# A change to a kernel

A Trainium2 kernel in raw Bass. Each change is traced through the code before it is run; then its result is given, and at the end why.

## The inputs

From the reference program:

~~~python
D_MODEL = 1024
BATCH = 1
SEQ = 256
DEPTH = 2
DEC_BATCH = 1
DEC_SEQ = 32
PAST_LEN = 128
CHUNK = 64
EPS = 1e-6
ROPE_THETA = 10000.0
NEG = -1e30
A_HEADS = 8
A_KV_HEADS = 2
A_GROUP = A_HEADS // A_KV_HEADS
A_HEAD_DIM = 64
WINDOW = 128
WIN_CHUNKS = WINDOW // CHUNK
A_SCALE = A_HEAD_DIM ** -0.5
B_HEADS = 8
B_NOPE = 64
B_ROPE = 32
B_V = 64
B_QK = B_NOPE + B_ROPE
Q_LORA = 256
KV_LORA = 128
B_SCALE = B_QK ** -0.5
Q_BLOCK = 128
MIX_WIDTH = A_HEADS * A_HEAD_DIM + B_HEADS * B_V
S0 = A_HEADS * A_HEAD_DIM
S1 = S0 + A_KV_HEADS * A_HEAD_DIM
S2 = S1 + A_KV_HEADS * A_HEAD_DIM
S3 = S2 + Q_LORA
S4 = S3 + KV_LORA
IN_WIDTH = S4 + B_ROPE
D_FF = 2816
N_EXPERTS = 8
TOP_K = 2
N_DENSE = (DEPTH + 1) // 2
N_MOE = DEPTH // 2
kernel_name = 'hybrid_swa_sink_mla_streaming_step'
~~~

The reference program's inputs, by name, type and shape:

~~~text
x_prompt: float32 [1, 256, 1024]
x_sample: float32 [1, 32, 1024]
cache_swa_k: float32 [2, 1, 128, 2, 64]
cache_swa_v: float32 [2, 1, 128, 2, 64]
cache_mla_ckv: float32 [2, 1, 128, 128]
cache_mla_krope: float32 [2, 1, 128, 32]
ln_attn: float32 [2, 1024]
w_in: float32 [2, 1024, 1184]
a_q_norm: float32 [2, 64]
a_k_norm: float32 [2, 64]
a_sinks: float32 [2, 8]
b_cq_norm: float32 [2, 256]
b_w_uq: float32 [2, 256, 768]
b_ckv_norm: float32 [2, 128]
b_w_ukv: float32 [2, 128, 1024]
b_qn_norm: float32 [2, 64]
b_qr_norm: float32 [2, 32]
b_kn_norm: float32 [2, 64]
b_kr_norm: float32 [2, 32]
w_o: float32 [2, 1024, 1024]
ln_ffn: float32 [2, 1024]
ffn_w_gate: float32 [1, 1024, 2816]
ffn_w_up: float32 [1, 1024, 2816]
ffn_w_down: float32 [1, 2816, 1024]
moe_router: float32 [1, 1024, 8]
moe_w_gate: float32 [1, 8, 1024, 2816]
moe_w_up: float32 [1, 8, 1024, 2816]
moe_w_down: float32 [1, 8, 2816, 1024]
~~~

## The kernel

This version passes the check below. Parts that the changes do not touch are left out, as marked.

~~~python
from contextlib import ExitStack
import concourse.bass as bass
from concourse import mybir
F32 = mybir.dt.float32
F32R = mybir.dt.float32r
I32 = mybir.dt.int32
U32 = mybir.dt.uint32
ALU = mybir.AluOpType
ACT = mybir.ActivationFunctionType
AX_X = mybir.AxisListType.X
P = 128
D = 1024
KD = D // P
SEQ, DEC = 256, 32
TOK = SEQ + DEC
ROWS = [P, P, DEC]
TOFF = [0, P, 2 * P]
CHUNK, WINDOW = 64, 128
HEADS, KVH, HD = 8, 2, 64
GRP = HEADS // KVH
NOPE, ROPE, VD, QK = 64, 32, 64, 96
# ... lines 22 to 24 left out
IN_W = S4 + ROPE
DFF = 2816
FT = DFF // P
# ... lines 28 to 32 left out
KOFF = [0, 128, 256, 384]
# ... lines 34 to 36 left out
KEYS_OF = [(0, 1), (0, 2), (2, 4)]
GRAN = DEC
MAIN = P // GRAN - 1
SLOTS = MAIN * GRAN
ROUNDS = (TOK + SLOTS - 1) // SLOTS
NJ = NE * ROUNDS
CW = 1024
# ... lines 44 to 51 stand in the diff
DW = 2 * P
DCH = DFF // DW
RING = 6
DENSE_PAIRS = 3
MOE_RING = 12
SLOT_W = 2048
ABSENT = 1000.0
CONST = {}
_at = 0
for _name, _w in (("ident", P), ("upper", P), ("ones", P), ("iota", P), ("c64", 2 * HD), ("s64", 2 * HD),
# ... lines 62 to 140 left out
DENSE = [(m, i) for i in range(DCH) for m in ("gate", "up")] + [("down", c, g) for c in range(2) for g in range(6)]
# ... lines 142 to 151 left out
def expert_plan():
    order = []
    for c in range(CHUNKS + 1):
        if c == 2:
            order += [("down", 0, h) for h in range(4)]
        if c < CHUNKS:
            order += [(m, c, h) for m in ("gate", "up") for h in range(4)]
    return order + [("down", c, h) for c in (1, 2) for h in range(4)]
def ffn_jobs():
    jobs = [(m, i) for i in range(DCH) for m in ("gate", "up")]
# ... lines 162 to 165 left out
def build(nc, a, out, consts):
# ... lines 167 to 176 left out
    before = {}
# ... lines 178 to 191 left out
    place.update({key: ("bank", n) for b in BANKED for n, key in enumerate(b)})
# ... lines 193 to 200 left out
    with ExitStack() as ctx:
        def sb(name, shape, dt=F32):
            return ctx.enter_context(nc.sbuf_tensor(name, shape, dt))
        def sem(name):
            return ctx.enter_context(nc.semaphore(name))
# ... lines 206 to 238 left out
        XN, HT = 0, 3 * D
# ... lines 240 to 254 left out
        carve = Carve(PHASE)
# ... lines 256 to 285 left out
        carve = Carve(PHASE + 2 * SLOT_W * DENSE_PAIRS)
# ... lines 287 to 292 left out
        xg = at("xg", HT, [P, KD, SLOTS])
# ... lines 294 to 297 left out
        carve = Carve(PHASE + 16384, 64)
        cnt = carve("cnt", 16)
        pick = carve("pick", 3, SLOTS, dt=F32R)
        next_gate = carve("next_gate", 3)
        slot_gate = carve("slot_gate", 1)
        next_row = carve("next_row", 1, dt=U32)
# ... lines 304 to 311 stand in the diff
        carve = Carve(PHASE + 24320, 64)
        xT1 = carve("xT1", KD, P)
        ln_wide = yT[:, :, :, :].rearrange("p a b c -> p (a b c)")[:, 0:D]
        route = Carve(attention_end)
        assert route.at >= carve.at
        everything = route("routing", 640 - 16)
        lg, mx8, idf, oh1, oh2, goh, gtmp = (everything[:, 32 * i:32 * i + 3 * NE].rearrange("p (t e) -> p t e", t=3) for i in range(7))
        both = everything[:, 96:160].rearrange("p (j x) -> p j x", j=2)
        dlt = everything[:, 224:236].rearrange("p (t x) -> p t x", t=3)
        gate, possel = (everything[:, c0:c0 + 3 * (NJ + 1)].rearrange("p (t x) -> p t x", t=3) for c0 in (240, 320))
# ... lines 322 to 326 left out
        ps = ctx.enter_context(nc.psum_tensor("ps", [P, 8, 512], F32))
# ... lines 328 to 340 left out
        unit_used = sem("unit_used")
# ... lines 342 to 392 left out
        table_out = sem("table_out")
# ... lines 394 to 404 left out
        xg_high = sem("xg_high")
# ... lines 406 to 408 left out
        row_halves = sem("row_halves")
        xn_high = sem("xn_high")
        xn_split = sem("xn_split")
        gathered = sem("gathered")
        rows_out = sem("rows_out")
        xgT_half = sem("xgT_half")
# ... lines 415 to 423 stand in the diff
        row_split = sem("row_split")
        sums_in = sem("sums_in")
        sel_ready = sem("sel_ready")
        y_half = sem("y_half")
        y_high = sem("y_high")
        y_low = sem("y_low")
# ... lines 430 to 440 left out
        def found(key):
# ... lines 442 to 444 left out
            if family == "bank":
                return bank_full, bank_out, key[3], n + 1, key[3], 1
            return ffn_full, ffn_out, n % 4, n // 4 + 1, 2 * (n % 4), 2
        def pair(key, rows=P):
            *_, b, n = found(key)
            return ps[0:rows, b:b + n, :].rearrange("p a b -> p (a b)")
        def slot(key, n, w):
            s = slot_of[key]
            return ring[:, s, 0:n * w].rearrange("p (n w) -> p n w", n=n)
        def w_ukv(l, half):
            key, at_ = ((("in", l, 2, 0), KD * (IN_W - 1024)), (("uq", l), 2 * HEADS * QK))[half]
# ... lines 456 to 473 stand in the diff
        def wait_out(eng, key):
            _, emptied, i, n, *_ = found(key)
            eng.wait_ge(emptied[i], n)
        def wait_room(eng, key):
            _, emptied, i, n, *_ = found(key)
            if n > 1:
# ... lines 480 to 504 left out
        for n, key in enumerate(DENSE):
            if key[0] != "down":
# ... lines 507 to 519 left out
        def dense_size(key):
            return SLOT_W if key[0] != "down" or key[2] < 5 else SLOT_W // 2
# ... lines 522 to 528 left out
        def _(sp):
            for t in TILES:
                src = a["x_sample"][0] if t == 2 else a["x_prompt"][0, t * P:(t + 1) * P, :]
                sp.dma_start(xres[0:ROWS[t], t, :], src).then_inc(loaded_x[t], 16)
            def source(key):
# ... lines 534 to 540 left out
                if kind in ("gate", "up"):
# ... lines 542 to 560 left out
            for key in plan:
# ... lines 562 to 575 left out
                else:
                    src, n, w = source(key)
                    sp.dma_start(slot(key, n, w), src).then_inc(w_ready[slot_of[key]], 16)
# ... lines 579 to 581 left out
            def load_unit(u, e):
                kind, c, h = EXPERT[u]
                if kind != "down":
                    n, wd = 2, WIDTH[c]
                    src = a["moe_w_" + kind][0, bass.ds(e, 1)].rearrange("o (k p) n -> p (o k) n", p=P)[:, 2 * h:2 * h + 2, CW * c:CW * c + wd]
                else:
                    n, wd = KUNIT[c][h], D
                    k0 = CW // P * c + sum(KUNIT[c][0:h])
                    src = a["moe_w_down"][0].rearrange("e (k p) n -> p (e k) n", p=P)[:, bass.ds(e * FT + k0, n), :]
                sp.dma_start(unit_at(u)[:, 0:n * wd].rearrange("p (n w) -> p n w", n=n), src).then_inc(unit_in[u % MOE_RING], 16)
# ... lines 592 to 620 left out
        def _(pool):
# ... lines 622 to 637 left out
            for l in range(DEPTH):
# ... lines 639 to 668 left out
                def rope_part(i):
# ... lines 670 to 678 left out
                    dst = qkb[0:r, i % 2, :].rearrange("p (h w) -> p h w", h=HEADS)
                    pool.tensor_copy(dst[:, :, NOPE:QK], bh(own, HEADS)).then_inc(rope_ready, 1)
# ... lines 681 to 712 left out
                pool.tensor_tensor(tick[:, i:i + 1], C("ident")[:, 0:1], C("ident")[:, 0:1], ALU.mult)
# ... lines 714 to 720 left out
            pool.wait_ge(table_out, 1)
# ... lines 722 to 727 left out
            with pool.Fori(0, last) as j:
                pool.wait_ge(table_out, j + 2)
# ... lines 730 to 751 left out
        def _(act):
# ... lines 753 to 758 left out
            def split_hi(src, n, hi, size):
                A(hi[:, 0:size], src[:, 0:size], ACT.Copy).then_inc(hi_ready, 1)
# ... lines 761 to 789 left out
            for l in range(DEPTH):
                for step in ACT_ORDER[l]:
# ... lines 792 to 851 left out
                    elif kind == "tqbe":
# ... lines 853 to 855 left out
                        v = ps[:, 1, 0:3 * P].rearrange("p (i c) -> p i c", c=P)
                        A(ckvT[:, k0:k0 + P], v[:, 2, :], ACT.Copy)
                        A(cqT[:, :, TOFF[t]:TOFF[t] + P], v[:, 0:2, :], ACT.Copy).then_inc(latent_out, 1)
                    elif kind == "isq":
# ... lines 860 to 869 left out
                        else:
# ... lines 871 to 873 left out
                            A(vb[0:r, t, :].rearrange("p (h c) -> p h c", h=HEADS), kv[:, :, NOPE:NOPE + VD], ACT.Copy).then_inc(vb_ready, 1)
# ... lines 875 to 882 left out
                    elif kind == "tie":
# ... lines 884 to 888 left out
                        dst = qTb[0:QK, :, TOFF[t]:TOFF[t] + r] if what == "q" else kTb[0:QK, :, KOFF[t]:KOFF[t] + r]
                        if what == "q":
                            act.wait_ge(gain_set, 1)
                            free(A(dst, v, ACT.Copy, scale=gain_q[0:QK, l:l + 1]), ("titem", l, i))
                        else:
                            free(A(dst, v, ACT.Copy), ("titem", l, i))
                    elif kind == "e":
# ... lines 896 to 899 left out
                        if t == 2:
                            n, w = KVH, P + DEC
                            src = pair(("s", l, g))
                        else:
                            n, w = (HEADS, P) if t == 0 else (4, 2 * P)
                            src = sp_[:, b, :]
                        if typ == "a":
                            A(es[:, g % 4, 0:n], dsk[:, g % 4, 0:n], ACT.Exp)
                        for h in range(n):
                            c0 = 512 * h if t == 2 else w * h
                            ins = A(sp_[:, b, w * h:w * h + w], src[:, c0:c0 + w], ACT.Exp, bias=nb[:, g % 4, h:h + 1],
# ... lines 911 to 915 left out
                    elif kind == "pe":
# ... lines 917 to 922 left out
                        if t < 2:
                            free(A(pT[:, b, :], pair(key), ACT.Copy), key)
                        else:
                            v = pair(key).rearrange("p (g k c) -> p g k c", g=4, k=2)[:, 0:KVH]
                            dst = pT[:, b, :].rearrange("p (g k c) -> p g k c", g=4, k=2)[:, 0:KVH]
                            A(dst[:, :, 0, :], v[:, :, 0, :], ACT.Copy)
                            free(A(dst[0:DEC, :, 1, :], v[0:DEC, :, 1, :], ACT.Copy), key)
                    elif kind == "oe":
# ... lines 931 to 934 left out
                        free(A(hT[:, k0:k0 + n, TOFF[t]:TOFF[t] + P], pair(key)[:, 0:P * n].rearrange("p (k c) -> p k c", k=n), ACT.Copy), key)
                    elif kind == "toe":
# ... lines 937 to 939 left out
                        free(A(hT[:, :, TOFF[t]:TOFF[t] + ROWS[t]], v, ACT.Copy), ("to", l, t))
                    elif kind == "th":
# ... lines 942 to 944 left out
                        if t == 1:
                            for k0 in (0, 4):
# ... lines 947 to 950 left out
                                A(hT_hi[:, k0:k0 + 4, P:2 * P], hT[:, k0:k0 + 4, P:2 * P], ACT.Copy).then_inc(tok_hi, 1)
                            continue
                        wait_out(act, ("hf", 0, t))
                        A(hT_hi[:, :, TOFF[t]:TOFF[t] + ROWS[t]], hT[:, :, TOFF[t]:TOFF[t] + ROWS[t]], ACT.Copy).then_inc(tok_hi, 1)
                    elif kind == "xh":
# ... lines 956 to 959 left out
                        A(xn_hi[0:r, t, :], xn[0:r, t, :], ACT.Copy).then_inc(xn_high, 1)
# ... lines 961 to 979 left out
                if l == 0:
                    def activations(i):
                        b = i % 2
                        wait_full(act, ("gate", i))
                        if i >= 2:
                            wait_out(act, ("up", i - 2))
                        g = pair(("gate", i)).rearrange("p (f c) -> p f c", f=2)[:, :, 0:TOK]
                        free(A(sg[:, b, :, :], g, ACT.Silu), ("gate", i))
                    def act_high(i):
                        wait_out(act, ("up", i))
                        A(aT_hi[:, 2 * i:2 * i + 2, :], aa[:, i % 2, :, :], ACT.Copy).then_inc(dense_hi, 1)
                    def down_out(c):
                        for h in range(2):
# ... lines 993 to 996 left out
                            free(A(yT[:, h, :, :], v, ACT.Copy), ("dn", c, h))
                    for n in range(DENSE_PAIRS, ND):
# ... lines 999 to 1002 left out
                        if n == DENSE.index(("down", 0, 5)) + DENSE_PAIRS:
# ... lines 1004 to 1008 left out
            A(xn_hi[:, 1, 0:512], xn[:, 1, 0:512], ACT.Copy).then_inc(xn_high, 1)
# ... lines 1010 to 1012 left out
            A(xn_hi[:, 1, 512:D], xn[:, 1, 512:D], ACT.Copy).then_inc(xn_high, 1)
            act.dma_start(xs_rows[TOFF[1]:TOFF[1] + P, :], xn[:, 1, :]).then_inc(scaled_saved, 16)
            A(warm[:, 1:2], warm[:, 0:1], ACT.Copy).then_inc(y_taken, 1)
            for half in range(2):
                act.wait_ge(gathered, half + 1)
                A(xr[0:SLOTS, 512 * half:512 * half + 512], ps[0:SLOTS, 4 + half, :], ACT.Copy).then_inc(rows_out, 1)
            def tokens_first_half(count, b):
                A(xg[:, 0:4, :], ps[:, b, :].rearrange("p (k c) -> p k c", c=P)[:, :, 0:SLOTS], ACT.Copy).then_inc(xg_high, 1)
            act.wait_ge(xgT_half, 1)
            tokens_first_half(1, 2)
            act.wait_ge(plan_ready, 1)
            more = act.value_load(nround[0:1, 0:1], min_val=0, max_val=ROUNDS - 1)
            def expert(j, final):
                A(warm[:, 0:1], warm[:, 0:1], ACT.Silu)
                def silu(c):
# ... lines 1028 to 1039 stand in the diff
                    for g in range(MAIN):
                        ins = A(y_out[GRAN * g:GRAN * g + GRAN, D_LANE:D], wide(6)[SLOTS:P, D_TAIL * g:D_TAIL * g + D_TAIL], ACT.Copy)
                    ins.then_inc(y_tail, 1)
                    A(y_out[0:SLOTS, 0:D_LANE], wide(6)[0:SLOTS, 0:D_LANE], ACT.Copy, scale=slot_gate[0:SLOTS, 0:1])
                    act.wait_ge(y_tail, j + 1)
                    A(y_out[0:SLOTS, D_LANE:D], y_out[0:SLOTS, D_LANE:D], ACT.Copy, scale=slot_gate[0:SLOTS, 0:1]).then_inc(y_taken, 1)
                def last_output():
                    act.wait_ge(row_moved, j + 1)
                    act.wait_ge(y_half, 1)
                    A(y_hi[0:SLOTS, 0:512], ps[0:SLOTS, 6, :], ACT.Copy, scale=slot_gate[0:SLOTS, 0:1]).then_inc(y_high, 1)
                    for g in range(MAIN):
                        if D_TAIL * (g + 1) > 512:
                            act.wait_ge(y_half, 2)
                        ins = A(y_out[GRAN * g:GRAN * g + GRAN, D_LANE:D], wide(6)[SLOTS:P, D_TAIL * g:D_TAIL * g + D_TAIL], ACT.Copy)
                    ins.then_inc(y_tail, 1)
                    A(y_hi[0:SLOTS, 512:D_LANE], ps[0:SLOTS, 7, 0:D_LANE - 512], ACT.Copy, scale=slot_gate[0:SLOTS, 0:1]).then_inc(y_high, 1)
# ... lines 1056 to 1069 stand in the diff
                    output()
            last = act.snap(more * NE + (NE - 1))
            with act.Fori(0, last) as j:
                expert(j, False)
            expert(last, True)
        @block.vector
        def _(dve):
# ... lines 1077 to 1085 left out
            def split_lo(src, n_done, hi, lo, size):
                dve.wait_ge(hi_ready, n_done)
                V.tensor_tensor(lo[:, 0:size], src[:, 0:size], hi[:, 0:size].bitcast(F32), ALU.subtract).then_inc(lo_ready, 1)
# ... lines 1089 to 1127 left out
            def rotate(dst, src, name, l, t, heads, t1, t2, perm=False):
                rc, rsn, w = rot[name]
                r, cls, hw = ROWS[t], min(t, 1), w // 2
                x = src.rearrange("p (h w) -> p h w", h=heads) if len(src.shape) == 2 else src
# ... lines 1132 to 1136 left out
                if perm:
                    u = u.rearrange("p (g i) w -> p g i w", g=KVH)
                    v = v.rearrange("p (g i) w -> p g i w", g=KVH)
                    dst = dst.rearrange("p (i g w) -> p g i w", g=KVH, i=GRP)
                    for g in range(KVH):
                        ins = V.tensor_tensor(dst[:, g], u[:, g], v[:, g], ALU.add)
                    return ins
                return V.tensor_tensor(dst, u, v, ALU.add)
# ... lines 1145 to 1150 left out
            def expert_tables():
# ... lines 1152 to 1157 left out
                link(V.tensor_tensor(prow, C("ident"), C("iota"), ALU.mult))
# ... lines 1159 to 1177 left out
            for l in range(DEPTH):
                for step in DVE_ORDER[l]:
# ... lines 1180 to 1186 left out
                    elif kind == "ln":
                        dve.wait_ge(ln_done, 1)
                        V.tensor_copy(ln_cols[:, :], ps[:, 0, 0:4 * KD]).then_inc(ln_evac, 1)
# ... lines 1190 to 1286 left out
                    elif kind == "i2":
# ... lines 1288 to 1296 left out
                        dst = qkb[0:r, i % 2, :].rearrange("p (h w) -> p h w", h=HEADS)
                        if what == "q":
# ... lines 1299 to 1303 left out
                            rotate(dst[:, :, NOPE:QK], rt0[0:r, :], "b_qr_norm", l, t, HEADS, tmp2[:, 0:256], tmp2[:, 256:512]).then_inc(item_ready, 1)
                        else:
                            dve.wait_ge(vb_ready, [n for n, (k_, _) in enumerate(ITEMS) if k_ == "k"].index(i) + 1 + KEYS * l)
                            x = v.rearrange("p (h w) -> p h w", h=HEADS)
                            free(V.tensor_tensor(dst[:, :, 0:NOPE], x[:, :, 0:NOPE], bc(rsi[0:r, 0:8], NOPE), ALU.mult), ("item", l, i))
                    elif kind == "sm":
# ... lines 1310 to 1321 left out
                        else:
                            n, w = (HEADS, P) if t == 0 else (4, 2 * P)
                            src = pair(key).rearrange("p (h c) -> p h c", h=n)
                            dst = sp_[:, b, :].rearrange("p (h c) -> p h c", h=n)
                            free(V.tensor_tensor(dst, src, bh(C("mask0" if t == 0 else "mask1" + typ), n), ALU.add), key)
                            wait_out(dve, key)
                            link(V.reduce_max(mx[:, g % 4, 0:n], dst, AX_X))
# ... lines 1329 to 1396 left out
                if l == 0:
                    dense_lo_part(2)
                    def activations(i):
# ... lines 1400 to 1402 left out
                        wait_out(dve, ("gate", i))
# ... lines 1404 to 1410 left out
                    for n in range(DENSE_PAIRS, ND):
# ... lines 1412 to 1415 left out
                        if n == DENSE.index(("down", 0, 5)) + DENSE_PAIRS:
# ... lines 1417 to 1430 left out
            def row_of(marks_, rows_):
                V.scalar_tensor_tensor(out=next_row[0:SLOTS, :], in0=marks_, scalar=pcol[0:SLOTS, 1:2], in1=rows_,
                                       op0=ALU.add, op1=ALU.max).then_inc(table_out, 1)
# ... lines 1434 to 1446 left out
            def picks(col):
                V.tensor_copy(tag[:, :, 0:1], gate[:, :, col])
                picked(col)
            def table(count):
                dve.wait_ge(table_full, count)
                V.tensor_copy(next_gate[0:SLOTS, :], ps[0:SLOTS, 4, 0:3]).then_inc(gate_out, 1)
                dve.wait_ge(gate_out, count)
                row_of(next_gate[0:SLOTS, 2:3], next_gate[0:SLOTS, 1:2])
            def tokens_second_half(b):
                V.tensor_copy(xg[:, 4:8, :], ps[:, b, :].rearrange("p (k c) -> p k c", c=P)[:, :, 0:SLOTS]).then_inc(xg_ready, 1)
# ... lines 1457 to 1463 left out
            for q in range(ROUNDS):
                ins = V.tensor_tensor(gate[:, :, NE * q:NE * q + NE], goh[:, :, :], gtmp[:, :, :], ALU.add)
# ... lines 1466 to 1468 left out
            dve.wait_ge(table_full, 1)
            V.tensor_copy(next_gate[0:SLOTS, :], ps[0:SLOTS, 7, 0:3]).then_inc(gate_out, 1)
            dve.wait_ge(gate_out, 1)
            row_of(next_gate[0:SLOTS, 2:3], next_gate[0:SLOTS, 1:2])
            dve.wait_ge(plan_ready, 1)
            more = dve.value_load(nround[0:1, 0:1], min_val=0, max_val=ROUNDS - 1)
            def expert(j, final):
# ... lines 1476 to 1501 stand in the diff
            expert(last, True)
            def result_low(n, src, c):
                dve.wait_ge(y_high, n)
                V.scalar_tensor_tensor(out=y_lo[0:SLOTS, c], in0=src, scalar=slot_gate[0:SLOTS, 0:1], in1=y_hi[0:SLOTS, c].bitcast(F32),
                                       op0=ALU.mult, op1=ALU.subtract).then_inc(y_low, 1)
            def result_rows(half):
                c = slice(512 * half, 512 * half + 512)
                dve.wait_ge(rows_full, 2 * half + 1)
                V.tensor_tensor(xres[:, 0:2, c], xres[:, 0:2, c], ps[:, 2 * half:2 * half + 2, :], ALU.add).then_inc(rows_summed, 1)
                dve.wait_ge(rows_full, 2 * half + 2)
                V.tensor_tensor(xres[0:DEC, 2, c], xres[0:DEC, 2, c], ps[0:DEC, 4 + half, :], ALU.add).then_inc(rows_summed, 1)
            result_low(1, ps[0:SLOTS, 6, :], slice(0, 512))
            result_low(2, ps[0:SLOTS, 7, 0:D_LANE - 512], slice(512, D_LANE))
# ... lines 1515 to 1519 left out
        def _(pe):
            mm_ = nc.tensor.matmul
            tr = nc.tensor.transpose
# ... lines 1523 to 1528 left out
            for _ in range(3):
                mm_(ps[:, 1, 0:2 * P], hT[:, 0, 0:P], hT[:, 0, 0:2 * P], start=True, stop=True)
            pe.wait_ge(loaded_i, 16)
            pe.wait_ge(loaded_ln, 32)
            ident = C("ident")
            tr(ps[:, 0, 0:4 * KD], ln_rows[0:4 * KD, :], ident[0:4 * KD, 0:4 * KD]).then_inc(ln_done, 1)
            def busy(v, n, w=2 * P):
                for _ in range(n):
                    mm_(v[:, 0:w], ident, cst[:, 0:w], start=True, stop=True)
            def route(out, rows_T, k, start, stop):
                return mm_(out[:, 0:8 * NE].rearrange("p (c e) -> p c e", c=8), rows_T, bh(wr[:, k, :], 8), start=start, stop=stop)
            def turn(key, src, rows):
                v = pair(key)
                for k in range(KD):
                    ins = tr(v[:, k * P:k * P + rows], src[0:rows, k * P:(k + 1) * P], ident[0:rows, 0:rows])
                full(ins, key)
            def turn_back(key, src_T, src):
                wait_room(pe, key)
                wait_out(pe, src)
                v = pair(key)
                for t in range(3):
                    ins = tr(v[0:ROWS[t], t * P:(t + 1) * P], src_T[:, TOFF[t]:TOFF[t] + ROWS[t]], ident)
                full(ins, key)
            for l in range(DEPTH):
                for step in PE_ORDER[l]:
                    kind, *which = step
                    if step in WAITING[l] and kind in ("p", "o", "s"):
                        wait_out(pe, ("za", l, 1, 0))
                        busy(ps[:, 0, :], WAITING[l][step])
                    if kind == "hf" and l == 1:
# ... lines 1559 to 1565 left out
                        for k in range(4 if t == 1 else KD):
                            ins = tr(pair(key)[:, k * P:k * P + r], xres[0:r, t, k * P:(k + 1) * P], ident[0:r, 0:r])
# ... lines 1568 to 1571 left out
                    elif kind == "hfb":
                        key = ("hf", l, 1)
                        wait_out(pe, ("wo", l, 1, 1))
                        for k in range(4, KD):
                            ins = tr(pair(key)[:, k * P:(k + 1) * P], xres[:, 1, k * P:(k + 1) * P], ident)
                        full(ins, key)
                    elif kind == "h" and l == 1 and which[0] < 2:
# ... lines 1579 to 1583 left out
                        for k in range(KD):
                            if k == 4:
                                wait_out(pe, ("tz", KD - 1))
                            ins = tr(pair(key)[:, k * P:(k + 1) * P], xres[:, t, k * P:(k + 1) * P], ident)
                        full(ins, key)
                    elif kind in ("h", "hf"):
# ... lines 1590 to 1593 left out
                        if kind == "hf" and t == 1:
                            v = pair(key)
                            pe.wait_ge(rows_first, 1)
                            for k in range(KD):
# ... lines 1598 to 1600 left out
                                ins = tr(v[:, k * P:(k + 1) * P], scaled1[:, k * P:(k + 1) * P], ident)
# ... lines 1602 to 1605 left out
                    elif kind == "za" and which[0] == 2:
# ... lines 1607 to 1610 left out
                        for k in range(KD):
                            for j in range(4):
                                wk = ("in", l, j // 2, k // 4)
                                weights(wk)
                                mm_(v[DEC * j:DEC * j + DEC, 0:256], hT[:, k, TOFF[2]:TOK],
# ... lines 1616 to 1618 left out
                        for k in range(KD):
                            ins = mm_(v[0:DEC, 512:512 + IN_W - S3], hT[:, k, TOFF[2]:TOK], slot(wk, 8, IN_W - S3)[:, k, :],
                                      start=(k == 0), stop=(k == KD - 1))
                        full(ins, key)
                    elif kind == "wo" and which[0] == 2:
# ... lines 1624 to 1626 left out
                        for k in range(KD):
                            for j in range(4):
                                wk = ("wo", l, j // 2, k // 4)
                                weights(wk)
                                ins = mm_(pair(key)[DEC * j:DEC * j + DEC, 0:256], hT[:, k, TOFF[2]:TOK],
                                          slot(wk, 4, 512)[:, k % 4, 256 * (j % 2):256 * (j % 2) + 256], start=(k == 0), stop=(k == KD - 1))
                        full(ins, key)
                    elif kind in ("za", "wo"):
# ... lines 1635 to 1648 left out
                        for k in range(4 * q, 4 * q + 4):
                            ins = mm_(pair(key), hT[:, k, TOFF[t]:TOFF[t] + P], slot(wk, 4, 512)[:, k % 4, :],
# ... lines 1651 to 1653 left out
                    elif kind == "zc":
# ... lines 1655 to 1660 left out
                        for k in range(KD):
                            ins = mm_(pair(key)[:, 0:IN_W - S3], hT[:, k, TOFF[t]:TOFF[t] + P], slot(wk, 8, IN_W - S3)[:, k, :],
                                      start=(k == 0), stop=(k == KD - 1))
                        full(ins, key)
                    elif kind == "tc":
# ... lines 1666 to 1673 left out
                        tr(v[:, 0:P], kc[:, l, :], ident)
# ... lines 1675 to 1691 left out
                    elif kind == "tqb":
# ... lines 1693 to 1698 left out
                        tr(ps[:, 1, 2 * P:3 * P], ckv[:, t, :], ident).then_inc(latent_full, 1)
# ... lines 1700 to 1796 left out
                    elif kind in ("o", "ob"):
# ... lines 1798 to 1815 left out
                        if t < 2:
                            heads = heads_of(g)
                            per_kv = len(heads) // KVH
                            for i in range(per_kv):
                                for k, kt in enumerate(kts):
                                    for kv in range(KVH):
                                        n = per_kv * kv + i
                                        c0 = P * (len(kts) * n + k)
                                        ins = mm_(v[HD * kv:HD * kv + HD, P * i:P * i + P], value(kt, heads[n]), pT[:, b, c0:c0 + P],
                                                  start=(k == 0), stop=(k == len(kts) - 1))
                        else:
                            probs = pT[:, b, :].rearrange("p (g k c) -> p g k c", g=4, k=2)
                            halved = ("ob", g) in PE_ORDER[l]
                            for kv in (which_half,) if halved else range(KVH):
                                o = v[:, HD * kv:HD * kv + HD] if kv == 0 else v[:, 512:512 + HD]
                                for h4 in range(1 if typ == "a" else GRP):
                                    c0, n = (0, P) if typ == "a" else (DEC * h4, DEC)
                                    for k, kt in enumerate(kts):
                                        ins = mm_(o[c0:c0 + n], probs[0:KROWS[kt], kv, k, c0:c0 + n], value(kt, GRP * kv + h4),
# ... lines 1835 to 1854 left out
                    elif kind == "rob":
                        key = ("ro", l, 1)
                        busy(ps[:, 0, :], 1, 4 * P)
# ... lines 1858 to 1861 left out
                    elif kind == "to":
# ... lines 1863 to 1870 left out
                        for y in range(2):
                            ins = tr(pair(key)[:, P * y:P * y + P], xn[:, 2, P * y:P * y + P], ident)
                        full(ins, key)
                if l == 0:
                    wait_tile(pe, l, 0)
                    wait_tile(pe, l, 1)
                    busy(pair(("gate", 0)), 3)
                    pe.wait_ge(tok_ready, 3)
                    for n, (kind, i, *rest) in enumerate(DENSE):
                        hi, lo = w_hi[n % DENSE_PAIRS], w_lo[n % DENSE_PAIRS]
                        if kind != "down":
# ... lines 1882 to 1885 left out
                            for f in range(2):
                                for k in range(KD):
                                    if (n, f, k) == (0, 0, 4):
                                        pe.wait_ge(tok_ready, 4)
                                    for m, (w, x) in enumerate(((hi, hT_hi), (hi, hT_lo), (lo, hT_hi))):
                                        ins = mm_(pair(key)[:, 512 * f:512 * f + TOK], w[:, k, f * P:(f + 1) * P], x[:, k, :],
# ... lines 1892 to 1902 left out
                        for k in range(last + 1):
                            for d in range(4):
                                for m, (w, x) in enumerate(((hi, aT_hi), (hi, aT_lo), (lo, aT_hi))):
                                    kk = 4 * g + k
                                    ins = mm_(pair(("dn", i, d // 2))[:, 512 * (d % 2):512 * (d % 2) + TOK], w[:, k, d * P:(d + 1) * P],
# ... lines 1908 to 1919 left out
            for n, t in enumerate(found_first):
                if n == 2:
                    busy(ps[:, 0, :], 1, 3 * P)
                pe.wait_ge(members, n + 1)
                r = ROWS[t]
                for kind, name in enumerate(("upper", "ones")):
                    ins = mm_(pair(key)[:, 0:32], C(name, r), marked(t, kind)[0:r, :], start=(n == 0 and kind == 0),
                              stop=(n == 2 and kind == 1))
            full(ins, key)
            def table(count):
                pe.wait_ge(pick_ready, count)
                for t in range(3):
                    ins = mm_(ps[0:SLOTS, 4, 0:3], pick[:, t, :].bitcast(F32), tag[:, t, :], start=(t == 0), stop=(t == 2))
                ins.then_inc(table_full, 1)
            def turn_rows(count):
                pe.wait_ge(xr_full, 16 * (count - 1))
                for k in range(KD):
                    ins = tr(ps[:, 4 + k // 4, (k % 4) * P:(k % 4) * P + SLOTS], xr[0:SLOTS, k * P:(k + 1) * P], ident[0:SLOTS, 0:SLOTS])
                ins.then_inc(xgT_full, 1)
            busy(ps[:, 0, :], 1, 4 * P)
            pe.wait_ge(pick_ready, 1)
            for half in range(2):
                c = slice(512 * half, 512 * half + 512)
                for part, rows, split in ((0, xn_hi, xn_high), (1, xn_lo, xn_split)):
                    pe.wait_ge(split, 3 + half)
                    for t in TILES:
                        r = ROWS[t]
                        ins = mm_(ps[0:SLOTS, 4 + half, :], pick[0:r, t, :], rows[0:r, t, c], start=(part == 0 and t == TILES[0]),
                                  stop=(part == 1 and t == TILES[-1]))
                ins.then_inc(gathered, 1)
            for half in range(2):
                pe.wait_ge(rows_out, half + 1)
                for k in range(4):
                    ins = tr(ps[:, 2 + half, k * P:k * P + SLOTS], xr[0:SLOTS, 512 * half + k * P:512 * half + (k + 1) * P], ident[0:SLOTS, 0:SLOTS])
                ins.then_inc((xgT_half, xgT_full)[half], 1)
            pe.wait_ge(gates_set, 1)
            for t in range(3):
                ins = mm_(ps[0:SLOTS, 7, 0:3], pick[:, t, :].bitcast(F32), tag[:, t, :], start=(t == 0), stop=(t == 2))
# ... lines 1958 to 1960 left out
            def expert(j, final):
                def wait_unit(u):
                    pe.wait_ge(unit_in[u % MOE_RING], j * MOE_FILLS + 16 * (u // MOE_RING + 1))
                def lanes(b, x, w, main, tail, first, last):
                    for c0 in range(0, main, 512):
                        c1 = min(c0 + 512, main)
                        for g in range(MAIN):
                            ins = mm_(ps[GRAN * g:GRAN * g + GRAN, b + c0 // 512, 0:c1 - c0], x[:, GRAN * g:GRAN * g + GRAN], w[:, c0:c1],
                                      start=first, stop=last)
                        for g in range(MAIN):
                            at_ = tail * g
                            if c0 <= at_ < c1:
                                ins = mm_(ps[SLOTS:P, b + c0 // 512, at_ - c0:at_ - c0 + tail], x[:, GRAN * g:GRAN * g + GRAN],
                                          w[:, main:main + tail], start=(first and at_ == c0),
                                          stop=(last and (g == MAIN - 1 or at_ + tail >= c1)))
                    return ins
                def project(kind, c, h):
# ... lines 1978 to 1995 stand in the diff
                    wait_unit(u)
                    w = unit_at(u)[:, 0:n * D].rearrange("p (k c) -> p k c", k=n)
                    for k in range(n):
                        ins = lanes(6, am[:, c % 2, k0 + k, :], w[:, k, :], D_LANE, D_TAIL, c == 0 and h == 0 and k == 0, u == len(EXPERT) - 1 and k == n - 1)
                    ins.then_inc(unit_used, 1)
                for half in range(2):
                    pe.wait_ge((xg_high, xg_ready)[half], j + 1)
                    project("gate", 0, 2 * half)
                    project("gate", 0, 2 * half + 1)
                for h in range(4):
                    project("up", 0, h)
# ... lines 2007 to 2044 stand in the diff
                        down(2, h)
                    return
                for half in range(2):
                    for h in range(4):
                        u, n, k0 = unit["down", 2, h], KUNIT[2][h], sum(KUNIT[2][0:h])
                        if half == 0:
                            wait_unit(u)
                        w = unit_at(u)[:, 0:n * D].rearrange("p (k c) -> p k c", k=n)
                        for k in range(n):
                            x, last_k = am[:, 0, k0 + k, :], h == 3 and k == n - 1
                            c0, c1 = 512 * half, min(512 * half + 512, D_LANE)
                            for g in range(MAIN):
                                mm_(ps[GRAN * g:GRAN * g + GRAN, 6 + half, 0:c1 - c0], x[:, GRAN * g:GRAN * g + GRAN], w[:, k, c0:c1],
                                    start=False, stop=last_k)
                            for g in range(MAIN):
                                at_ = D_TAIL * g - c0
                                if 0 <= at_ < c1 - c0:
                                    ins = mm_(ps[SLOTS:P, 6 + half, at_:at_ + D_TAIL], x[:, GRAN * g:GRAN * g + GRAN], w[:, k, D_LANE:D],
                                              start=False, stop=(last_k and at_ + D_TAIL == c1 - c0))
# ... lines 2064 to 2069 left out
            for half in range(2):
# ... lines 2071 to 2073 left out
                for t in range(3):
                    mm_(ps[:, banks[t], :], sel[0:SLOTS, t, :], y_hi[0:SLOTS, c], start=True, stop=False)
                pe.wait_ge(y_low, 2 * half + 1)
                for t in range(3):
                    ins = mm_(ps[:, banks[t], :], sel[0:SLOTS, t, :], y_lo[0:SLOTS, c], start=False, stop=True)
# ... lines 2079 to 2087 left out
def shape_constants():
# ... lines 2089 to 2094 left out
    put("ident", np.eye(P))
# ... lines 2096 to 2099 left out
        half = w // 2
# ... lines 2101 to 2134 left out
~~~

## The check

Each version is built for the chip and then run in the instruction-level simulator with its race detector on. The run must end, and the outputs must be finite and agree with the reference within bounds. A version can fail by a data race, a semaphore race, a deadlock, NaN or inf, wrong values, a read of memory that it has not written, or a refusal by the build. The simulator fills memory that was never written with NaN and refuses most reads of bytes that still belong to an earlier tile. The race detector takes semaphore waits and drains, with what follows from them, as order. Queue order serves between TensorE's matmuls and transposes, except in the row-tile case below; on another engine it does not order a compute instruction's write after an earlier compute instruction's read, whatever the distance. It also counts as data races, when nothing orders them, two engines on one PSUM bank and 32-partition quadrant, reads included; two matmuls from different row tiles of one tiling mode into one bank and quadrant; and two Pool instructions in which different Q7 cores both read or both write the same 16 partitions, the cores being counted from each operand's start partition. A wait on an engine's compute instruction covers its earlier compute instructions. Most reads of SBUF or PSUM bytes last written under another tensor's name are refused, padding included.

## Change 1, to the kernel above

~~~diff
--- before.py
+++ after.py
@@ -44,8 +44,8 @@
 CHUNKS = (DFF + CW - 1) // CW
 WIDTH = [min(CW, DFF - CW * c) for c in range(CHUNKS)]
 KUNIT = [[2, 2, 2, 2], [2, 2, 2, 2], [2, 2, 1, 1]]
-TAIL = [w // (MAIN + 1) // P * P for w in WIDTH]
-LANE_W = [w - t for w, t in zip(WIDTH, TAIL)]
+BLOCKS = [w // P for w in WIDTH]
+HALF = P // 2
 D_TAIL = D // (MAIN + 1)
 D_LANE = D - D_TAIL
 SPARE = TOK + P
@@ -304,8 +304,7 @@
         slot_row = carve("slot_row", 1, dt=U32)
         row_at = carve("row_at", 4)
         xr = carve("xr", D)
-        sgm = carve("sgm", max(LANE_W))
-        act_m = carve("act_m", max(LANE_W))
+        sgm = carve("sgm", CW // P, SLOTS)
         am = carve("am", 2, CW // P, SLOTS)
         y_out = carve("y_out", D)
         sel = carve("sel", 3, P, dt=F32R)
@@ -415,9 +414,6 @@
         xg_ready = sem("xg_ready")
         silu_done = sem("silu_done")
         act_done = sem("act_done")
-        aT_full = sem("aT_full")
-        aT_first = sem("aT_first")
-        aT_second = sem("aT_second")
         y_taken = sem("y_taken")
         y_added = sem("y_added")
         y_tail = sem("y_tail")
@@ -456,18 +452,8 @@
             return ring[:, slot_of[key], at_:at_ + 512]
         def wide(b, rows=P):
             return ps[0:rows, b:b + 2, :].rearrange("p a b -> p (a b)")
-        def turned_parts(c, bank):
-            n, m = TAIL[c] // P, LANE_W[c] // P
-            s0, s1 = 4 * bank, min(4 * bank + 4, m)
-            src = ps[:, 4 + bank, :].rearrange("p (s c) -> p s c", c=P)
-            parts = [(am[:, c % 2, s0:s1, :], src[:, 0:s1 - s0, 0:SLOTS])]
-            for i in range(n):
-                gs = [g for g in range(MAIN) if s0 <= n * g + i < s1]
-                if gs:
-                    at_ = n * gs[0] + i - s0
-                    dst = am[:, c % 2, m + i, GRAN * gs[0]:GRAN * (gs[-1] + 1)].rearrange("p (g c) -> p g c", c=GRAN)
-                    parts.append((dst, src[:, at_:at_ + n * (len(gs) - 1) + 1:n, SLOTS:P]))
-            return parts
+        def blocks(b, c):
+            return ps[:, b:b + 2, :].rearrange("p a (s c) -> p (a s) c", c=P)[:, 0:BLOCKS[c], 0:SLOTS]
         def wait_full(eng, key):
             filled, _, i, n, *_ = found(key)
             eng.wait_ge(filled[i], n)
@@ -1028,12 +1014,7 @@
                     act.wait_ge(unit_used, j * len(EXPERT) + (unit["gate", c, 3] + 1))
                     if c:
                         act.wait_ge(act_done, j * CHUNKS + c)
-                    A(sgm[:, 0:LANE_W[c]], wide(0)[:, 0:LANE_W[c]], ACT.Silu).then_inc(silu_done, 1)
-                def turned(c):
-                    act.wait_ge(aT_full, j * CHUNKS + (c + 1))
-                    for dst, src in turned_parts(c, 0):
-                        ins = A(dst, src, ACT.Copy)
-                    ins.then_inc(aT_first, 1)
+                    A(sgm[:, 0:BLOCKS[c], :], blocks(0, c), ACT.Silu).then_inc(silu_done, 1)
                 def output():
                     act.wait_ge(row_moved, j + 1)
                     act.wait_ge(unit_used, j * len(EXPERT) + len(EXPERT))
@@ -1056,14 +1037,11 @@
                     act.wait_ge(y_tail, j + 1)
                     A(y_hi[0:SLOTS, D_LANE:D], y_out[0:SLOTS, D_LANE:D], ACT.Copy, scale=slot_gate[0:SLOTS, 0:1]).then_inc(y_high, 1)
                 silu(0)
-                turned(0)
                 silu(1)
-                turned(1)
                 silu(2)
                 if not final:
                     act.wait_ge(xgT_full, j + 2)
                     tokens_first_half(j + 2, 4)
-                turned(2)
                 if final:
                     last_output()
                 else:
@@ -1476,26 +1454,18 @@
                 def activations(c):
                     dve.wait_ge(silu_done, j * CHUNKS + (c + 1))
                     dve.wait_ge(unit_used, j * len(EXPERT) + (unit["up", c, 3] + 1))
-                    V.tensor_tensor(act_m[:, 0:LANE_W[c]], sgm[:, 0:LANE_W[c]], wide(2)[:, 0:LANE_W[c]], ALU.mult).then_inc(act_done, 1)
-                def turned(c):
-                    dve.wait_ge(aT_full, j * CHUNKS + (c + 1))
-                    for dst, src in turned_parts(c, 1):
-                        ins = V.tensor_copy(dst, src)
-                    ins.then_inc(aT_second, 1)
+                    V.tensor_tensor(am[:, c % 2, 0:BLOCKS[c], :], sgm[:, 0:BLOCKS[c], :], blocks(2, c), ALU.mult).then_inc(act_done, 1)
                 if not final:
                     picks(bass.ds(j + 1, 1))
                 activations(0)
                 if not final:
                     dve.wait_ge(row_moved, j + 1)
                     table(j + 2)
-                turned(0)
                 activations(1)
-                turned(1)
                 activations(2)
                 if not final:
                     dve.wait_ge(xgT_full, j + 2)
                     tokens_second_half(5)
-                turned(2)
             last = dve.snap(more * NE + (NE - 1))
             with dve.Fori(0, last) as j:
                 expert(j, False)
@@ -1978,18 +1948,16 @@
                     u, wd = unit[kind, c, h], WIDTH[c]
                     wait_unit(u)
                     w = unit_at(u)[:, 0:2 * wd].rearrange("p (k c) -> p k c", k=2)
+                    b = 0 if kind == "gate" else 2
                     for k in (2 * h, 2 * h + 1):
-                        ins = lanes(0 if kind == "gate" else 2, xg[:, k, :], w[:, k % 2, :], LANE_W[c], TAIL[c], k == 0, k == KD - 1)
+                        for n in range(BLOCKS[c]):
+                            for half in range(2):
+                                c0 = P * n + HALF * half
+                                ins = mm_(ps[HALF * half:HALF * half + HALF, b + n // 4, P * (n % 4):P * (n % 4) + SLOTS], w[:, k % 2, c0:c0 + HALF],
+                                          xg[:, k, :], start=(k == 0 and n % 4 == 0), stop=(k == KD - 1 and n in (3, BLOCKS[c] - 1)))
                     ins.then_inc(unit_used, 1)
-                def turn_chunk(c):
+                def wait_turned(c):
                     pe.wait_ge(act_done, j * CHUNKS + (c + 1))
-                    for k in range(LANE_W[c] // P):
-                        r = P if k < MAIN * TAIL[c] // P else SLOTS
-                        ins = tr(ps[:, 4 + k // 4, (k % 4) * P:(k % 4) * P + r], act_m[0:r, k * P:(k + 1) * P], ident[0:r, 0:r])
-                    ins.then_inc(aT_full, 1)
-                def wait_turned(c):
-                    pe.wait_ge(aT_first, j * CHUNKS + (c + 1))
-                    pe.wait_ge(aT_second, j * CHUNKS + (c + 1))
                 def down(c, h):
                     u, n = unit["down", c, h], KUNIT[c][h]
                     k0 = sum(KUNIT[c][0:h])
@@ -2007,38 +1975,25 @@
                 if not final:
                     table(j + 2)
                 pe.wait_ge(silu_done, j * CHUNKS + 1)
-                project("gate", 1, 0)
-                project("gate", 1, 1)
-                if not final:
-                    pe.wait_ge(table_out, j + 2)
-                turn_chunk(0)
-                project("gate", 1, 2)
-                project("gate", 1, 3)
+                for h in range(4):
+                    project("gate", 1, h)
+                wait_turned(0)
                 for h in range(4):
                     project("up", 1, h)
-                wait_turned(0)
                 pe.wait_ge(y_taken, j + 1)
                 for h in range(4):
                     down(0, h)
                 pe.wait_ge(silu_done, j * CHUNKS + 2)
-                project("gate", 2, 0)
-                project("gate", 2, 1)
-                turn_chunk(1)
-                project("gate", 2, 2)
-                project("gate", 2, 3)
+                for h in range(4):
+                    project("gate", 2, h)
+                wait_turned(1)
                 for h in range(4):
                     project("up", 2, h)
-                wait_turned(1)
                 if not final:
+                    pe.wait_ge(table_out, j + 2)
                     turn_rows(j + 2)
-                down(1, 0)
-                down(1, 1)
-                if not final:
-                    pe.wait_ge(xg_high, j + 2)
-                    pe.wait_ge(xg_ready, j + 2)
-                turn_chunk(2)
-                down(1, 2)
-                down(1, 3)
+                for h in range(4):
+                    down(1, h)
                 wait_turned(2)
                 if not final:
                     for h in range(4):
~~~

### Trace

1. The diff, hunk by hunk.
- Constants: `TAIL`, `LANE_W` go; `BLOCKS`, `HALF` come.
- SBUF: `sgm` becomes [P, 8, SLOTS], `act_m` goes; `am`, `y_out`, `sel` move down.
- Semaphores: `aT_full`, `aT_first`, `aT_second` go.
- Helpers: `turned_parts` goes, `blocks(b, c)` comes as a PSUM view of banks b, b+1.
- ACT: `silu` writes 3-D `sgm` from banks 0-1; `turned` goes (definition and three calls).
- DVE: `activations` writes `am` from `sgm` and banks 2-3; `turned` goes.
- PE `project`: weights become stationary, `xg` moving; output is 64 partitions by 96 columns in banks 0-3. `turn_chunk` goes; `wait_turned` waits on `act_done`.
- PE order: chunk transposes go, the `table_out` wait moves before `turn_rows`, the `xg_high`/`xg_ready` waits after `turn_rows` go, and `wait_turned(0)`, `(1)` come before `up`.

2. Constants. GRAN = 32, MAIN = 3, SLOTS = 96. WIDTH = [1024, 1024, 768], so BLOCKS = [8, 8, 6]. `KUNIT` sums are 8, 8, 6, which agree. The old TAIL was [256, 256, 128], so max(LANE_W) = 768. The new `sgm` holds 8*96 = 768 words, the same, and 768 words of `act_m` are freed. The carve shrinks by 3072 bytes, so space cannot run out here.

3. Is the new projection the right product? `mm_` computes lhsT.T @ rhs. lhsT is `w[:, k % 2, c0:c0 + HALF]`, [128, 64]; rhs is `xg[:, k, :]`, [128, 96]. The output has 64 partitions and 96 columns, as the slice has. For n = 5, half = 1, c0 = 704: bank b+1, columns 128-223, partitions 64-127. Row p of block n is therefore hidden column 128n + p. `down` reads `am[:, c % 2, k0 + k, :]` against weight rows viewed as `(k p)`, which is the same numbering. The old transposes made this layout from the lanes; now it arises directly. Values agree.

4. Is the operand form legal? M = 64 at output partitions 0 and 64, K = 128, N = 96, all in one bank (last column 384 + 96 = 480). The Trainium skill's TensorE page takes the column tile from the output's start partition and allows 0/32/64/96. All 128 rows are used by both halves, so there are no two row tiles; the halves are different quadrants. Closed.

5. Do the start flags lose partial sums? Start is `k == 0 and n % 4 == 0`. At k = 0: n = 0 half 0 clears bank b quadrants 0-1; n = 0 half 1 clears quadrants 2-3. Then n = 1, 2, 3 run without start onto clear bits and overwrite. n = 4 does the same for bank b+1. At k = 1 to 7 there is no start and all add. The Trainium skill's PSUM page says a first matmul clears the whole bank on the quadrants written, and that later groups in disjoint columns overwrite; no second start falls in a bank × quadrant. Stop comes at k = 7 for n = 3 and n = 7 (or 5 for chunk 2), each half, the last write in each bank × quadrant. Closed.

6. Does any reader see unwritten PSUM? `blocks` merges a (step 512) and s (step 128, 4 of them) into one step of 128, then takes 0:BLOCKS[c] and 0:96. For c = 2 it reads blocks 0-5, exactly those written, on all 128 partitions. `sgm` has the same [128, BLOCKS, 96] shape under its own name. For c = 2 `am` blocks 6-7 are stale but `down` reads only 6. DVE has one PSUM input and one SBUF input. Closed.

7. Gate banks 0-1. `silu(0)` reads them after `unit_used` for gate 0,3. PE rewrites them for chunk 1 after `silu_done >= 3j+1`, for chunk 2 after 3j+2. For expert j+1, gate 0 has no silu wait of its own. Who orders it after `silu(2)`? `wait_turned(2)` waits `act_done >= 3j+3`; the increment is from `activations(2)`, which waited `silu_done >= 3j+3`. Ordered.

8. Up banks 2-3. `activations(0)` reads them; PE's `up` 1 now comes after `wait_turned(0)`, `act_done >= 3j+1`. `up` 2 comes after 3j+2, `up` 0 of j+1 after 3j+3. The added early waits are needed, since the `turn_chunk` waits on `act_done` went. Before j = 0, `tokens_first_half(1, 2)` reads bank 2, and the loop waits `xg_high` and `xg_ready` before `up`. Ordered.

9. `sgm` reuse. `silu(1)`, `silu(2)` wait `act_done >= 3j+c`. `silu(0)` of j+1 skips that wait (c = 0), but waits `unit_used` for that expert's gate 0,3, issued by PE after `act_done >= 3j+3`. Ordered through PE.

10. `am` reuse, now written by DVE alone. `activations(2)` writes half 0, which `down(0, h)` reads. It waits `unit_used` for `up` 2,3. In `expert_plan` the order is gate0, up0, gate1, up1, down0, gate2, up2, down1, down2; PE issues the same order, so that count covers the down 0 units. `activations(0)` of j+1 waits up 0,3 of j+1, after all of expert j's downs; `activations(1)` likewise for half 1. Reads: `down(0)` after `wait_turned(0)`, `down(1)` after `wait_turned(1)`, `down(2)` after `wait_turned(2)`. Ordered.

11. Banks 4-5 with the moved wait. `table(j + 2)` writes bank 4 after `up` 0. DVE copies it, increments `gate_out`, waits, then `row_of` increments `table_out`. PE waits `table_out >= j+2` before `turn_rows`, which writes banks 4 and 5. ACT and DVE read those after `xgT_full`. Next writer: `table(j + 3)` in expert j+1, after that expert's waits `xg_high >= j+2` and `xg_ready >= j+2`. The dropped waits in the middle of down 1 guarded only `turn_chunk(2)`. Closed. `xg` itself is overwritten after `xgT_full`, which follows all of `up` 2's matmuls on PE.

12. Deadlock? DVE: picks, activations(0), `row_moved >= j+1`, table, activations(1). PE issues `table(j + 2)` before anything that waits for activations(0), and its first DVE need after it is `act_done` 3j+1, which needs only silu(0) and up 0. `act_done` 3j+2 needs `row_moved` j+1 and `table_full` j+2, the latter already issued. Pool's printed loop waits `table_out` j+2, which DVE supplies independently of PE's later work. ACT: silu(0..2), `xgT_full` j+2, then output after `unit_used` 36(j+1). PE never waits in expert j for that output; `y_taken >= j+1` comes from the previous one. No cycle in the printed lines. In the last expert the `not final` steps drop on all three engines alike.

13. Semaphores: `act_done` has one incrementer, three per expert, and waits count upward. Removed names appear in no printed line after the change; hidden lines cannot be checked for them.

14. Moved addresses: `am`, `y_out`, `sel` shift into bytes of the same carve. `am` and `y_out` get first writes during the experts, each full before its read. Which attention or dense buffers overlay the carve, and where `sel` is first written, are in left-out lines; nothing printed shows a conflict.

15. Weighing: no fault is found. The riskiest new access is DVE writing `am[:, c % 2, ...]` while PE may still read it; `dve.wait_ge(unit_used, j * len(EXPERT) + (unit["up", c, 3] + 1))` closes it. The remaining doubt lies in the shifted carve over unprinted overlays. The forecast is a pass.

Verdict before the run: it passes the check (chance of passing: 84 in 100).

### Result

The version passed the check. It also gave the right result on a Trainium2 chip.

## Why change 1 passed

A near version failed with a data race:

~~~text
PsumBankConflict: PSUM bank conflict (core 0): PE WRITE(ps) and the earlier DVE READ(ps) both use PSUM bank 2, partitions 0-31, and nothing orders them: the earlier instruction is DVE instruction #510 and engine PE is only synchronized with DVE instructions through #509.
Prior Instruction I-2983 : DVE TensorTensor wait:S[unit_used]>=R[DVE_tmp_2980] out=[dt.float32@am_122_set:[[1536, 128], [1, 768]]] in=[dt.float32@sgm_121_set:[[768, 128], [1, 768]], dt.float32@ps_set+1024:[[4096, 128], [128, 8], [1, 96]]] op=AluOpType.mult  update:S[act_done]++1
[cut]
~~~

From that version to this one:

~~~diff
--- before.py
+++ after.py
@@ -1976,29 +1976,23 @@
                     table(j + 2)
                 pe.wait_ge(silu_done, j * CHUNKS + 1)
-                project("gate", 1, 0)
-                project("gate", 1, 1)
-                project("gate", 1, 2)
-                project("gate", 1, 3)
+                for h in range(4):
+                    project("gate", 1, h)
+                wait_turned(0)
                 for h in range(4):
                     project("up", 1, h)
-                wait_turned(0)
                 pe.wait_ge(y_taken, j + 1)
                 for h in range(4):
                     down(0, h)
                 pe.wait_ge(silu_done, j * CHUNKS + 2)
-                project("gate", 2, 0)
-                project("gate", 2, 1)
-                project("gate", 2, 2)
-                project("gate", 2, 3)
+                for h in range(4):
+                    project("gate", 2, h)
+                wait_turned(1)
                 for h in range(4):
                     project("up", 2, h)
-                wait_turned(1)
                 if not final:
                     pe.wait_ge(table_out, j + 2)
                     turn_rows(j + 2)
-                down(1, 0)
-                down(1, 1)
-                down(1, 2)
-                down(1, 3)
+                for h in range(4):
+                    down(1, h)
                 wait_turned(2)
                 if not final:
~~~

The easiest place to break it is the reuse of PSUM banks 2-3. `activations(c)` reads them through `blocks(2, c)`, and the next `project("up", ...)` restarts them with `start=(k == 0 and n % 4 == 0)`. In the old kernel `turn_chunk(0)` and `turn_chunk(1)` stood before `up` 1 and `up` 2, and each opened with `pe.wait_ge(act_done, j * CHUNKS + (c + 1))`. The change deletes them, and `wait_turned(c)` inherits that wait; it now stands before the `up` loop, so `act_done` covers DVE's read.

The near version had `wait_turned(0)` and `wait_turned(1)` after the `up` loops. Its message names a PE write and DVE #510's read of bank 2, with PE synchronised only through #509. The read starts at `ps_set+1024`, which is bank 2, and has 8 blocks, so it belongs to chunk 0 or 1; its output starts at `am_122_set` with no offset, which is half 0 of `am`, so it is chunk 0's. The PE write is then that of `up` 1, the only rewrite of bank 2 between chunk 0's `up` and the late `wait_turned(0)`. `silu_done` could not help, since ACT raises it before DVE multiplies.

The deciding rule is in the skill's PSUM page and the message: two engines on one bank and quadrant need an order. The stationary-weight product already gives `am` its layout, so no transpose is missed. The simulator passed and the chip gave the right result.

The trace in hindsight. The forecast was right. Step 8 decided it: it says the early waits are needed because `turn_chunk`'s wait on `act_done` went, which is the near version's fault. Steps 5, 7, 9 and 10 recount correctly, with 36 units per expert and three `act_done` increments. Step 12 rested on left-out lines for `row_moved`, step 13 for hidden uses of removed names, and step 14 for the overlays of the shifted carve and the first write of `sel`; the pass settles these for the simulator, and the chip run gave the right result.

To carry over. When a removed PE block held the wait on another engine's read of a PSUM bank, check that the same wait now stands before the first matmul that rewrites that bank, not merely before the consumer of the result.
